# A change to a kernel

A Trainium2 kernel in Tile for eight cores. Each change is traced through the code before it is run; then its result is given, and at the end why.

## The inputs

From the reference program:

~~~python
D_MODEL = 1024
BATCH = 1
SEQ = 1024
DEPTH = 1
GRID_W = 64
N_HEADS = 8
N_KV_HEADS = 2
HEAD_DIM = 64
ROPE_THETA = 10000.0
Q_BLOCK = 128
SSD_D_INNER = 1024
SSD_HEAD_DIM = 64
SSD_N_HEADS = SSD_D_INNER // SSD_HEAD_DIM
SSD_GROUPS = 2
SSD_HEADS_PER_GROUP = SSD_N_HEADS // SSD_GROUPS
SSD_D_STATE = 128
SSD_CONV_W = 5
SSD_CHUNK = 128
PEER_HEADS = 8
PEER_N_KEYS = 128
PEER_N_EXPERTS = PEER_N_KEYS * PEER_N_KEYS
PEER_D_QUERY = 256
PEER_D_HALF = PEER_D_QUERY // 2
PEER_TOPK = 16
PEER_TOKEN_BLOCK = 128
N_BRANCH = 2
EPS = 1e-6
ATT_Q_W = N_HEADS * HEAD_DIM
ATT_KV_W = N_KV_HEADS * HEAD_DIM
SSD_XBC_W = SSD_D_INNER + 2 * SSD_GROUPS * SSD_D_STATE
GATE_W = N_BRANCH * D_MODEL
IN_W = ATT_Q_W + 2 * ATT_KV_W + SSD_D_INNER + SSD_XBC_W + 2 * SSD_N_HEADS + GATE_W
kernel_name = 'hybrid_gqa_ssd_peer_encoder_block'
~~~

The reference program's inputs, by name, type and shape, before any split over the cores:

~~~text
x: bfloat16 [1, 1024, 1024]
c: bfloat16 [1, 1024]
ada_w: bfloat16 [1, 1024, 6144]
ada_b: bfloat16 [1, 6144]
norm1_w: bfloat16 [1, 1024]
w_in: bfloat16 [1, 1024, 5408]
q_gain: bfloat16 [1, 64]
k_gain: bfloat16 [1, 64]
conv_w: bfloat16 [1, 5, 1536]
conv_b: bfloat16 [1, 1536]
dt_bias_f: bfloat16 [1, 16]
dt_bias_b: bfloat16 [1, 16]
a_log_f: bfloat16 [1, 16]
a_log_b: bfloat16 [1, 16]
d_skip: bfloat16 [1, 16]
ssd_norm_w: bfloat16 [1, 1024]
w_attn_up: bfloat16 [1, 512, 1024]
w_ssd_up: bfloat16 [1, 1024, 1024]
w_out: bfloat16 [1, 1024, 1024]
norm2_w: bfloat16 [1, 1024]
peer_w_query: bfloat16 [1, 1024, 2048]
peer_keys1: bfloat16 [1, 8, 128, 128]
peer_keys2: bfloat16 [1, 8, 128, 128]
peer_u: bfloat16 [1, 16384, 1024]
peer_v: bfloat16 [1, 16384, 1024]
final_norm_w: bfloat16 [1024]
~~~

## The kernel

This version passes the check below. Parts that the changes do not touch are left out, as marked.

~~~python
import math
import ml_dtypes
import numpy as np
import concourse.bass as bass
import concourse.tile as tile
from concourse import mybir
F32 = mybir.dt.float32
BF = mybir.dt.bfloat16
I32 = mybir.dt.int32
AF = mybir.ActivationFunctionType
AL = mybir.AluOpType
AX = mybir.AxisListType
RG = [list(range(8))]
SHARD = ("core_a", "core_b", "hbm")
EPS = 1e-6
T = 16
NP = 8
def input_shard_spec():
    return {
        "ada_w": (None, None, SHARD),
        "ada_b": (None, SHARD),
        "peer_u": (None, SHARD, None),
        "peer_v": (None, SHARD, None),
    }
def _constants():
    i = np.arange(128)
    ident = np.eye(128)
    le = (i[:, None] <= i[None, :]).astype(np.float64)
    ge = (i[:, None] >= i[None, :]).astype(np.float64)
    gt = (i[:, None] > i[None, :]).astype(np.float64)
    lt = (i[:, None] < i[None, :]).astype(np.float64)
    ones = np.ones((128, 128))
    mean = np.full((128, 128), 1.0 / 1024)
    blk = np.zeros((128, 1024))
    for r in range(8):
        blk[64 + r, r * 128:(r + 1) * 128] = 1.0
    cb = np.concatenate([ident, le, ge, gt, lt, ones, mean, blk], axis=1).astype(ml_dtypes.bfloat16)
    inv = 10000.0 ** (-np.arange(0, 32, 2) / 32.0)
    tb = np.zeros((128, 2, 9, 16))
    for j in range(9):
        pos = 2 * j + i // 64 if j < 8 else i % 64
        ang = pos[:, None] * inv[None, :]
        tb[:, 0, j], tb[:, 1, j] = np.cos(ang), np.sin(ang)
    cf = tb.reshape(128, 288).astype(np.float32)
    code = [a * 16 + b for a, b in _pairs()]
    ci = np.concatenate([np.tile(i[None, :], (128, 1)), np.tile(np.array(code)[None, :], (128, 1))], axis=1).astype(np.int32)
    return cb, cf, ci
def _pairs():
    out = []
    for a, nb in ((0, 16), (1, 8), (2, 5), (3, 4), (4, 3)):
        out += [(a, b) for b in range(nb)]
    for a in (5, 6, 7):
        out += [(a, 0), (a, 1)]
    for a in range(8, 16):
        out += [(a, 0)]
    return out
def kernel(tc, ins, outs):
    _body(tc, ins, outs)
def _body(tc, ins, outs, dbg=None):
    nc = tc.nc
    V, S, G, PE, SP = nc.vector, nc.scalar, nc.gpsimd, nc.tensor, nc.sync
# ... lines 62 to 67 left out
    t_ci = nc.inline_tensor(cin, name="c_i32")
    def bc(ap, shape):
        return ap.to_broadcast(list(shape))
    def dump(name, ap):
        if dbg is not None:
            dbg(name, ap)
    from contextlib import ExitStack
    es = ExitStack()
    A = es.enter_context(tc.sbuf_pool(name="pA", bufs=1))
    U = es.enter_context(tc.sbuf_pool(name="pU", bufs=1))
    ps = es.enter_context(tc.psum_pool(name="ps", bufs=1))
    def big(dt=F32, w=1024):
        return ps.tile([128, w], dt, tag="big", bufs=3, name="big")
    def sm(dt=F32, w=512):
        return ps.tile([128, w], dt, tag="sm", bufs=2, name="sm")
    cb = A.tile([128, 1920], BF, name="cb")
    ci = A.tile([128, 178], I32, name="ci")
    ident = cb[:, 0:128]
    le, ge, gt, lt = (cb[:, 128 * k:128 * k + 128] for k in (1, 2, 3, 4))
    onesb, meanb = cb[:, 640:768], cb[:, 768:896]
    identf = A.tile([128, 128], F32, name="identf")
    onesf = A.tile([128, 128], F32, name="onesf")
    gltf = A.tile([128, 256], F32, name="gltf")
    vecT = A.tile([128, 64], F32, name="vecT")
    modT = A.tile([128, 48], F32, name="modT")
    uT = A.tile([128, 8, 2048], BF, name="uT")
    keysT = A.tile([128, 16, 128], BF, name="keysT")
    iox = A.tile([128, 128, T // 2], BF, name="iox")
    g2d = A.tile([128, 8, 128], BF, name="g2d")
    io16 = A.tile([128, 16, 16], BF, name="io16")
    unw = A.tile([128, 2048], BF, name="unw")
    unb = [unw[:, 0:1024], unw[:, 1024:2048]]
    r4b = [A.tile([128, 2048], BF, name=f"r4{i}") for i in range(2)]
    cnt = [0, 0]
    def un_tile():
        cnt[0] += 1
        return unb[cnt[0] % 2]
    def r4_tile():
        cnt[1] += 1
        return r4b[cnt[1] % 2]
    half = A.tile([128, 128], F32, name="half")
    Ub = U.tile([128, 24576], BF, name="Ub")
    def uview(off, n, a):
        return Ub[:, off // 2:off // 2 + n].rearrange("p (a b) -> p a b", a=a)
    def uf32(i):
        return Ub[:, 2048 * i:2048 * i + 2048].bitcast(F32)
    wau, wsu, wo = (uview(16384 * k, 8192, 8) for k in range(3))
    mid = ExitStack()
    M = mid.enter_context(tc.sbuf_pool(name="pM", bufs=1))
    b1 = ExitStack()
    B1 = b1.enter_context(tc.sbuf_pool(name="pB1", bufs=1))
    vst = B1.tile([64, 128], BF, name="vst")
    vst2 = B1.tile([32, 128], BF, name="vst2")
# ... lines 121 to 130 left out
        S.dma_start(out=vst[r0:r0 + 8, :], in_=ins[nm][0, :].rearrange("(a b) -> a b", b=128))
    S.dma_start(out=vst[32:38, :], in_=ins["ada_b"][0, :].rearrange("(a b) -> a b", b=128))
# ... lines 133 to 139 left out
    w_tm, w_xbc, w_z, w_g = w_all[:, :, 0:196], w_all[:, :, 196:580], w_all[:, :, 580:708], w_all[:, :, 708:964]
    ws_ = B1.tile([128, 8, 964], BF, name="ws_")
    wlo = B1.tile([128, 8, 128], BF, name="wlo")
    def wload(c0, col, w):
        SP.dma_start(out=w_all[:, :, c0:c0 + w], in_=ins["w_in"][0, :, bass.ds(col, w)].rearrange("(k p) c -> p k c", p=128))
    with nc.allow_non_contiguous_dma(reason="small columns"):
# ... lines 146 to 153 left out
        cf = B1.tile([128, 288], F32, name="cf")
        S.dma_start(out=cf[:], in_=t_cf[:, :])
        dtpar = M.tile([128, 10], BF, name="dtpar")
        gb = M.tile([128, 2, 64], BF, name="gb")
# ... lines 158 to 162 left out
    with nc.allow_non_contiguous_dma(reason="small columns"):
# ... lines 164 to 168 left out
    S.dma_start(out=ci[:], in_=t_ci[:, :])
# ... lines 170 to 173 left out
    cT = B1.tile([128, 8], F32, name="cT")
    S.activation(cT[:], pv0[:, 0:8], AF.Silu)
    chl = B1.tile([128, 8, 2], BF, name="chl")
# ... lines 177 to 181 left out
    n1, n2, sn = vecT[:, 8:16], vecT[:, 16:24], vecT[:, 24:32]
# ... lines 183 to 190 left out
    mymod = B1.tile([128, 6], F32, name="mymod")
# ... lines 192 to 199 left out
    a1 = A.tile([128, 8], F32, name="a1")
    a2 = A.tile([128, 8], F32, name="a2")
    g1h = A.tile([128, 8], F32, name="g1h")
    shl = B1.tile([128, 8, 2], BF, name="shl")
    V.scalar_tensor_tensor(a1[:], sc1, 1.0, n1, op0=AL.add, op1=AL.mult)
    V.scalar_tensor_tensor(a2[:], sc2, 1.0, n2, op0=AL.add, op1=AL.mult)
    V.tensor_scalar(g1h[:], g1, 0.5, None, op0=AL.mult)
    V.tensor_copy(shl[:, :, 0], sh1)
    V.tensor_tensor(shl[:, :, 1], sh1, shl[:, :, 0], op=AL.subtract)
    dump("modT", modT[:])
    hT = B1.tile([128, 8, 1024], BF, name="hT")
    ssq = B1.tile([128, 8], F32, name="ssq")
    rst = M.tile([128, 8], F32, name="rst")
    junk = Ub[:, 14336:15360]
    for t in range(8):
        S.activation(junk, xs_[t], AF.Square, accum_out=ssq[:, t:t + 1])
        pt = big(BF, 2048)
        for k in range(8):
            PE.transpose(pt[:, k * 128:(k + 1) * 128], xs_[t][:, k * 128:(k + 1) * 128], ident)
        V.tensor_copy(hT[:, :, t * 128:(t + 1) * 128], pt[:, 0:1024].rearrange("p (k s) -> p k s", k=8))
    V.tensor_scalar(rst[:], ssq[:], 1.0 / 1024, EPS, op0=AL.mult, op1=AL.add)
    G.tensor_tensor(rst[:], rst[:], half[:, 0:8], op=AL.pow)
    for k in range(8):
        S.activation(ws_[:, k, 0:196], w_tm[:, k, :], AF.Copy, scale=a1[:, k:k + 1])
        V.scalar_tensor_tensor(wlo[:, k, :], w_tm[:, k, 0:128], a1[:, k:k + 1], ws_[:, k, 0:128], op0=AL.mult, op1=AL.subtract)
    for k in range(8):
        V.tensor_scalar(ws_[:, k, 196:964], w_all[:, k, 196:964], a1[:, k:k + 1], None, op0=AL.mult)
    pbt = sm()
    for k in range(8):
        for e in range(2):
            PE.matmul(pbt[:, 0:196], bc(shl[:, k, e:e + 1], [128, 128]), w_tm[:, k, :], start=(k == 0 and e == 0), stop=(k == 7 and e == 1))
    btok = B1.tile([128, 196], F32, name="btok")
    V.tensor_copy(btok[:], pbt[:, 0:196])
    pbc = sm()
    for j in range(6):
        for k in range(8):
            PE.matmul(pbc[:, 2 * j:2 * j + 2], w_all[:, k, 196 + 128 * j:324 + 128 * j], shl[:, k, :], start=(k == 0), stop=(k == 7))
    bcol = B1.tile([128, 8], F32, name="bcol")
    V.tensor_reduce(bcol[:, 0:6], pbc[:, 0:12].rearrange("p (j e) -> p j e", e=2), axis=AX.X, op=AL.add)
    V.tensor_scalar(bcol[:, 4:6], bcol[:, 4:6], 0.5, None, op0=AL.mult)
    dgx = Ub[:, 11264:13312].bitcast(F32).rearrange("p (a b) -> p a b", a=8)
    rstb = B1.tile([128, 1024], F32, name="rstb")
    for t in range(8):
        S.activation(dgx[:, t, :], identf[:], AF.Copy, scale=rst[:, t:t + 1])
    p = big()
    for t in range(8):
        PE.matmul(p[:, t * 128:(t + 1) * 128], onesf[:], dgx[:, t, :], start=True, stop=True)
    S.copy(rstb[:], p[:])
    cosg = B1.tile([128, 8, 2, 2, 2, 16], F32, name="cosg")
    sing = B1.tile([128, 8, 2, 2, 2, 16], F32, name="sing")
    gbf = B1.tile([128, 2, 2, 2, 2, 16], F32, name="gbf")
    gv0 = gb[:].rearrange("p q (r h c) -> p q r h c", r=2, h=2)
    for q_, f_ in ((0, 0.125), (1, 1.0)):
        V.tensor_scalar(gbf[:, 0, q_], gv0[:, q_], f_, None, op0=AL.mult)
        V.tensor_scalar(gbf[:, 1, q_, :, 0, :], gv0[:, q_, :, 1, :], -f_, None, op0=AL.mult)
        V.tensor_scalar(gbf[:, 1, q_, :, 1, :], gv0[:, q_, :, 0, :], f_, None, op0=AL.mult)
    cfv = cf[:].rearrange("p (x j c) -> p x j c", x=2, j=9)
    for x, dst in enumerate((cosg, sing)):
        for q_ in range(2):
            for hf in range(2):
                G.tensor_tensor(dst[:, :, q_, 0, hf, :], cfv[:, x, 0:8, :], bc(gbf[:, x, q_, 0, hf, :].unsqueeze(1), [128, 8, 16]), op=AL.mult)
                G.tensor_tensor(dst[:, :, q_, 1, hf, :], bc(cfv[:, x, 8:9, :], [128, 8, 16]), bc(gbf[:, x, q_, 1, hf, :].unsqueeze(1), [128, 8, 16]), op=AL.mult)
    pv2 = sm(BF, 1024)
    PE.transpose(pv2[:, 0:18], vst2[0:18, :], cb[0:18, 0:18])
    V.tensor_copy(vecT[:, 38:56], pv2[:, 0:18])
    cwd = B1.tile([128, 15, 128], BF, name="cwd")
    knat = []
    for k, nm in enumerate(("peer_keys1", "peer_keys2")):
        kn = un_tile()
        SP.dma_start(out=kn[:].rearrange("p (h d) -> p h d", h=8), in_=ins[nm][0].rearrange("h k d -> k h d"))
        knat.append(kn)
    tok = M.tile([128, 8, 196], F32, name="tok")
    for tp in range(4):
        p = sm()
        for j in range(2):
            t = 2 * tp + j
            for k in range(8):
                two = [(0, 196, ws_[:, k, 0:196]), (0, 128, wlo[:, k, :])]
                for i, (c0, c1, w) in enumerate(two if k < 7 else two[::-1]):
                    PE.matmul(p[:, j * 196 + c0:j * 196 + c1], hT[:, k, t * 128:(t + 1) * 128], w, start=(k == 0 and i == 0), stop=(k == 7 and i == 1), skip_group_check=True)
            V.scalar_tensor_tensor(tok[:, t, :], p[:, j * 196:(j + 1) * 196], rst[:, t:t + 1], btok[:], op0=AL.mult, op1=AL.add)
    dump("tok", tok[:].rearrange("p a b -> p (a b)"))
    def proj(j, dst, func, scale=1.0):
        p = big()
        for k in range(8):
            for n in range(2):
                PE.matmul(p[:, n * 512:(n + 1) * 512], ws_[:, k, 196 + 128 * j:324 + 128 * j], hT[:, k, n * 512:(n + 1) * 512], start=(k == 0), stop=(k == 7))
        pf = uf32(j % 2)
        V.tensor_tensor(pf, p[:], rstb[:], op=AL.mult)
        src = pf
        if len(dst.shape) == 3:
            src = src.rearrange("p (s t) -> p s t", s=8)
        S.activation(dst, src, func, bias=bcol[:, j:j + 1], scale=scale)
    def transpose_u(lo, hi):
        for et in range(lo, hi):
            un = un_tile()
            SP.dma_start(out=un[:], in_=ins["peer_u"][0, et * 128:(et + 1) * 128, :])
            p = ps.tile([128, 2048], BF, tag="big", bufs=3, name="pu")[:, 0:1024]
            for k in range(8):
                PE.transpose(p[:, k * 128:(k + 1) * 128], un[:, k * 128:(k + 1) * 128], ident)
            (S.copy if et % 2 else V.tensor_copy)(uT[:, :, et * 128:(et + 1) * 128], p.rearrange("p (k e) -> p k e", k=8))
    raw = []
    for k in range(3):
        r = B1.tile([128, 1028], BF, name=f"raw{k}")
# ... lines 304 to 307 left out
    for s_ in range(2):
        pt = big(BF, 2048)
        for k in range(8):
            PE.transpose(pt[:, k * 128:(k + 1) * 128], knat[s_][:, k * 128:(k + 1) * 128], ident)
        V.tensor_copy(keysT[:].rearrange("p (h s) k -> p h s k", s=2)[:, :, s_, :], pt[:, 0:1024].rearrange("p (k s) -> p k s", k=8))
    dskd = M.tile([128, 128], BF, name="dskd")
    G.tensor_tensor(cwd[:], bc(ident.unsqueeze(1), [128, 15, 128]), bc(vecT[:, 38:53].unsqueeze(2), [128, 15, 128]), op=AL.mult)
    dskf = M.tile([128, 2], F32, name="dskf")
    V.tensor_copy(dskf[:], dtpar[:, 8:10])
    for h in range(2):
        hp = slice(64 * h, 64 * h + 64)
        V.tensor_scalar(dskd[hp, :], ident[hp, :], dskf[hp, h:h + 1], None, op0=AL.mult)
    xbc = []
    for k in range(3):
        p = big()
        for tap in range(5):
            for n in range(2):
                PE.matmul(p[:, n * 512:(n + 1) * 512], cwd[:, 5 * k + tap, :], raw[k][:, n * 512 + tap:n * 512 + tap + 512], start=(tap == 0), stop=(tap == 4))
        r = M.tile([128, 1024], BF, name=f"xbc{k}")
        S.activation(r[:], p[:], AF.Silu, bias=vecT[:, 53 + k:54 + k])
        xbc.append(r)
        transpose_u(2 * k, 2 * k + 2)
# ... lines 330 to 332 left out
    rqk = B1.tile([128, 16], F32, name="rqk")
    qn = uf32(3).rearrange("p (a b) -> p a b", a=8)
    t2 = dgx
    q0 = B1.tile([128, 8, 2, 64], BF, name="q0")
    QA, KA, KB, QB = (M.tile([128, 1024], BF, name=nm) for nm in ("QA", "KA", "KB", "QB"))
    for th in range(2):
# ... lines 339 to 361 left out
        for x, dst in enumerate((QA, KA, KB)):
            p = ps.tile([128, 1024], BF, tag="sm", bufs=2, name="pq")
# ... lines 364 to 368 left out
    vaug = M.tile([128, 8, 72], BF, name="vaug")
    V.memset(vaug[:, :, 64:72], 1.0)
    V.tensor_copy(vaug[:, :, 0:64], tok[:, :, 128:192])
    dtr = M.tile([128, 8, 4], F32, name="dtr")
    dab = M.tile([128, 8, 4], F32, name="dab")
    dt = M.tile([128, 8, 4], F32, name="dt")
    Adt = M.tile([128, 8, 4], F32, name="Adt")
    Adb = M.tile([128, 8, 4], BF, name="Adb")
    Ah = M.tile([128, 4], F32, name="Ah")
# ... lines 378 to 391 left out
    dec = M.tile([128, 64], F32, name="dec")
    S.activation(dec[:], pd[:, 0:64], AF.Exp)
    dtd = M.tile([128, 2, 8, 2], F32, name="dtd")
    for d in range(2):
        V.tensor_tensor(dtd[:, d], dt[:, :, 2 * d:2 * d + 2], dec[:, 16 * d:16 * d + 16].rearrange("p (c h) -> p c h", h=2), op=AL.mult)
    decj = M.tile([128, 8, 4], F32, name="decj")
    tot = dec[:, 32:64].rearrange("p (c h) -> p c h", h=4)
# ... lines 399 to 401 left out
    Xt = M.tile([128, 8, 128], BF, name="Xt")
    Bt = M.tile([128, 8, 128], BF, name="Bt")
    for k, (srcT, dst) in enumerate(((xsT, Xt), (BT, Bt))):
        p = big(BF, 2048)
        for c in range(8):
            PE.transpose(p[:, c * 128:(c + 1) * 128], srcT[:, c * 128:(c + 1) * 128], ident)
        (V.tensor_copy if k == 0 else S.copy)(dst[:], p[:, 0:1024].rearrange("p (c n) -> p c n", c=8))
    Xd = M.tile([128, 8, 2, 128], BF, name="Xd")
    Xv = Xt[:].rearrange("p c (h q) -> p c h q", h=2)
    for d in range(2):
        V.tensor_tensor(Xd[:, :, d, :].rearrange("p c (h q) -> p c h q", h=2), Xv, bc(dt[:, :, 2 * d:2 * d + 2].unsqueeze(3), [128, 8, 2, 64]), op=AL.mult)
    zs = M.tile([128, 1024], BF, name="zs")
    proj(3, zs[:], AF.Silu)
    gts = M.tile([128, 8, 2, 128], BF, name="gts")
    for k in range(2):
# ... lines 417 to 423 left out
    SP.dma_start(out=wau[0:64], in_=ins["w_attn_up"][0].rearrange("(h p) c -> p h c", p=64))
    SP.dma_start(out=wsu, in_=ins["w_ssd_up"][0].rearrange("(k p) c -> p k c", p=128))
    SP.dma_start(out=wo, in_=ins["w_out"][0].rearrange("(k p) c -> p k c", p=128))
    M2s = ExitStack()
    M2 = M2s.enter_context(tc.sbuf_pool(name="pM2", bufs=1))
    G.tensor_tensor(g2d[:], bc(ident.unsqueeze(1), [128, 8, 128]), bc(g2.unsqueeze(2), [128, 8, 128]), op=AL.mult)
    for k in range(8):
        G.tensor_scalar(wsu[:, k, :], wsu[:, k, :], sn[:, k:k + 1], 0.0, op0=AL.mult, op1=AL.add)
    Xe = M2.tile([128, 8, 2, 128], BF, name="Xe")
    for d in range(2):
        G.tensor_tensor(Xe[:, :, d, :].rearrange("p c (h q) -> p c h q", h=2), Xv, bc(dtd[:, d].unsqueeze(3), [128, 8, 2, 64]), op=AL.mult)
    transpose_u(6, 8)
    Sb = M2.tile([128, 8, 256], BF, name="Sb")
    Sf = M2.tile([128, 256], F32, name="Sf")
    pst = []
    for q in range(2):
        p = big()
        for jj in range(4):
            j = 4 * q + jj
            if j == 7:
                continue
            for d in range(2):
                c = j if d == 0 else 7 - j
                PE.matmul(p[:, jj * 256 + d * 128:jj * 256 + d * 128 + 128], Bt[:, c, :], Xe[:, c, d, :], start=True, stop=True)
        for jj in range(4):
            j = 4 * q + jj
# ... lines 450 to 459 left out
    DL = M2.tile([128, 2, 8, 2, 128], BF, tag="dm", bufs=1, name="DL")
    for d, mk in enumerate((gt, lt)):
        V.tensor_tensor(DL[:, d].rearrange("p c h s -> p (c h) s"), bc(mk.unsqueeze(1), [128, 16, 128]), bc(Adt2(M2, V, Adb, d).unsqueeze(2), [128, 16, 128]), op=AL.mult)
    E = M2.tile([128, 8, 2, 128], BF, name="E")
# ... lines 464 to 471 left out
    CB = M2.tile([128, 2, 8, 128], BF, name="CB")
    p = big()
    for c in range(8):
        PE.matmul(p[:, c * 128:(c + 1) * 128], BT[:, c * 128:(c + 1) * 128], CT[:, c * 128:(c + 1) * 128], start=True, stop=True)
    for d, mk in enumerate((le, ge)):
        V.tensor_tensor(CB[:, d], p[:].rearrange("p (c l) -> p c l", c=8), bc(mk.unsqueeze(1), [128, 8, 128]), op=AL.mult)
    Mm = M2.tile([128, 8, 2, 2, 128], BF, tag="dm", bufs=1, name="Mm")
    for h in range(2):
# ... lines 480 to 482 left out
    CE = M2.tile([128, 4, 1024], BF, name="CE")
    for x in range(4):
        d = x // 2
        p = big()
        for c in range(8):
            PE.matmul(p[:, c * 128:(c + 1) * 128], bc(Adb[:, c, x:x + 1], [128, 128]), (le, ge)[d], start=True, stop=True)
        S.activation(CE[:, x, :], p[:], AF.Exp)
        (V if x % 2 else G).tensor_tensor(CE[:, x, :], CE[:, x, :], CT[:], op=AL.mult)
    nmx = M2.tile([128, 8], F32, name="nmx")
    nmb = M2.tile([128, 8], BF, name="nmb")
    for i in range(8):
        p = big()
        for n in range(2):
            PE.matmul(p[:, n * 512:(n + 1) * 512], QA[:, i * 128:(i + 1) * 128], KA[:, n * 512:(n + 1) * 512], start=True, stop=False)
        for n in range(2):
            PE.matmul(p[:, n * 512:(n + 1) * 512], QB[0:64, i * 128:(i + 1) * 128], KB[0:64, n * 512:(n + 1) * 512], start=False, stop=True)
        V.tensor_reduce(nmx[:, i:i + 1], p[:], axis=AX.X, op=AL.max)
    V.tensor_scalar(nmb[:], nmx[:], -1.0, None, op0=AL.mult)
    transpose_u(14, 16)
    py = big()
    for n in range(2):
        PE.matmul(py[:, n * 512:(n + 1) * 512], dskd[:], xsT[:, n * 512:(n + 1) * 512], start=True, stop=False, skip_group_check=True)
    for c in range(8):
        for h in range(2):
            o = py[h * 64:(h + 1) * 64, c * 128:(c + 1) * 128]
            hs = slice(h * 64, (h + 1) * 64)
            mm = [(Xd[:, c, 0, hs], Mm[:, c, h, 0, :]), (Xd[:, c, 1, hs], Mm[:, c, h, 1, :])]
            if c > 0:
                mm.append((Sb[:, c, hs], CE[:, h, c * 128:(c + 1) * 128]))
            if c < 7:
                mm.append((Sb[:, 7 - c, 128 + h * 64:128 + (h + 1) * 64], CE[:, 2 + h, c * 128:(c + 1) * 128]))
            for i, (l, r) in enumerate(mm):
                PE.matmul(o, l, r, start=False, stop=(i == len(mm) - 1), skip_group_check=True)
    yR = r4_tile()
    yY = yR[:, 0:1024].rearrange("p (r t) -> p r t", r=8)
    yA = yR[0:64, 1024:2048].rearrange("p (r t) -> p r t", r=8)
    def a2a(dst, src):
        with tc.collective(replica_groups=RG, shared_outs=[dst], sems=1) as cc:
            (rv,) = cc.sems
            inc = cc.remote_dma_broadcast_einops(dst, src, remote_sem=rv, rearrange="R p S f -> S p R f")
            cc.wait_inc(rv, inc, acquire=[dst])
    payY = M2.tile([128, 8, 128], BF, name="payY")
    V.tensor_tensor(payY[:], py[:].rearrange("p (s t) -> p s t", s=8), zs[:].rearrange("p (s t) -> p s t", s=8), op=AL.mult)
    a2a(yY, payY[:])
    p = sm(BF, 1024)
    PE.transpose(p[64:72, 0:128], nmb[:], ident)
    V.tensor_tensor(QB[64:72, :].rearrange("p (a b) -> p a b", a=8), cb[64:72, 896:1920].rearrange("p (a b) -> p a b", a=8), bc(p[64:72, 0:128].unsqueeze(1), [8, 8, 128]), op=AL.mult)
    PT = [M2.tile([128, 2, 1024], BF, name=f"PT{i}") for i in range(4)]
    for kt in range(8):
        p = big()
        for n in range(2):
            PE.matmul(p[:, n * 512:(n + 1) * 512], KA[:, kt * 128:(kt + 1) * 128], QA[:, n * 512:(n + 1) * 512], start=True, stop=False)
        for n in range(2):
            PE.matmul(p[:, n * 512:(n + 1) * 512], KB[0:72, kt * 128:(kt + 1) * 128], QB[0:72, n * 512:(n + 1) * 512], start=False, stop=True)
        S.activation(PT[kt // 2][:, kt % 2, :], p[:], AF.Exp)
    po = big()
    for i in range(8):
        for kt in range(8):
            PE.matmul(po[:, i * 128:i * 128 + 65], PT[kt // 2][:, kt % 2, i * 128:(i + 1) * 128], vaug[:, kt, 0:65], start=(kt == 0), stop=(kt == 7))
    pov = po[:].rearrange("p (i c) -> p i c", i=8)
    rin = M2.tile([128, 8], F32, name="rin")
    V.reciprocal(rin[:], pov[:, :, 64])
    at = M2.tile([128, 8, 64], BF, name="at")
    V.tensor_tensor(at[:], pov[:, :, 0:64], bc(rin[:].unsqueeze(2), [128, 8, 64]), op=AL.mult)
    p = big(BF, 2048)
    for i in range(8):
        PE.transpose(p[0:64, i * 128:(i + 1) * 128], at[:, i, :], ident)
    payA = M2.tile([64, 8, 128], BF, name="payA")
    S.copy(payA[:], p[0:64, 0:1024].rearrange("p (s t) -> p s t", s=8))
    a2a(yA, payA[:])
    M2s.close()
    mid.close()
    D = es.enter_context(tc.sbuf_pool(name="pD", bufs=1, reuse_waits="tile"))
    X = es.enter_context(tc.sbuf_pool(name="pX", bufs=1, reuse_waits="tile"))
    Xb = X.tile([128, 16384], BF, name="Xb")
    wq = Xb[:].rearrange("p (a b) -> p a b", a=8)
    SP.dma_start(out=wq, in_=ins["peer_w_query"][0].rearrange("(k p) c -> p k c", p=128))
    x1T = D.tile([128, 8, 128], F32, name="x1T")
    h2o = D.tile([128, 8, 128], BF, name="h2o")
    gwT = D.tile([128, 3, 128], BF, name="gwT")
    h2T = D.tile([128, 8, 8, 128], BF, name="h2T")
    ssf = D.tile([128, 4], F32, name="ssf")
    rf = D.tile([128, 1], F32, name="rf")
    m3 = ExitStack()
    M = m3.enter_context(tc.sbuf_pool(name="pM3", bufs=1, reuse_waits="tile"))
    xown = M.tile([128, 1024], BF, name="xown")
    SP.dma_start(out=xown[:], in_=ins["x"][0, bass.ds(pid * 128, 128), :])
    pt = big(BF, 2048)
    for k in range(8):
        PE.transpose(pt[:, k * 128:(k + 1) * 128], xown[:, k * 128:(k + 1) * 128], ident)
    V.tensor_copy(x1T[:], pt[:, 0:1024].rearrange("p (k s) -> p k s", k=8))
    def row_scale(pr, sq_, dst):
        for k in range(8):
            PE.matmul(pr[:, 0:1], sq_[:, k, :], meanb[:, 0:1], start=(k == 0), stop=(k == 7))
        col = M.tile([128, 1], F32, name="col")
        dgc = M.tile([128, 128], F32, name="dgc")
        V.tensor_scalar(col[:], pr[:, 0:1], EPS, None, op0=AL.add)
        G.tensor_tensor(col[:], col[:], half[:, 0:1], op=AL.pow)
        V.tensor_scalar(dgc[:], identf[:], col[:], None, op0=AL.mult)
        PE.matmul(pr[:, 128:256], onesf[:], dgc[:], start=True, stop=True)
        V.tensor_copy(dst[:], pr[:, 128:256])
    sqy = M.tile([128, 8, 128], BF, name="sqy")
    V.tensor_tensor(sqy[:], yY, yY, op=AL.mult)
    pr = sm()
    rs2 = M.tile([128, 128], F32, name="rs2")
    row_scale(pr, sqy, rs2)
    p1 = [sm(), sm()]
    for d in range(8):
        for k in range(8):
            PE.matmul(p1[d // 4][:, d % 4 * 128:d % 4 * 128 + 128], wsu[:, k, d * 128:(d + 1) * 128], yY[:, k, :], start=(k == 0), stop=(k == 7))
    p0 = big()
    for d in range(8):
        for h in range(8):
            PE.matmul(p0[:, d * 128:(d + 1) * 128], wau[0:64, h, d * 128:(d + 1) * 128], yA[:, h, :], start=(h == 0), stop=(h == 7))
    ma = M.tile([128, 8, 128], F32, name="ma")
    mb = M.tile([128, 8, 128], F32, name="mb")
    mg = M.tile([128, 8, 128], BF, name="mg")
    V.scalar_tensor_tensor(mb[:], gR[:, :, 1, :], 1.0, bc(rs2[:].unsqueeze(1), [128, 8, 128]), op0=AL.add, op1=AL.mult)
    for q in range(2):
        dq = slice(4 * q, 4 * q + 4)
        V.tensor_tensor(mb[:, dq], mb[:, dq], p1[q][:].rearrange("p (a b) -> p a b", a=4), op=AL.mult)
    for q in range(2):
        dq = slice(4 * q, 4 * q + 4)
        V.scalar_tensor_tensor(ma[:, dq], gR[:, dq, 0, :], 1.0, p0[:, 512 * q:512 * q + 512].rearrange("p (a b) -> p a b", a=4), op0=AL.add, op1=AL.mult)
        V.tensor_tensor(mg[:, dq], ma[:, dq], mb[:, dq], op=AL.add)
    sq1 = M.tile([128, 8, 128], BF, name="sq1")
    for q in range(2):
        pm2 = sm()
        for x in range(4):
            d = 4 * q + x
            for k in range(8):
                PE.matmul(pm2[:, x * 128:(x + 1) * 128], wo[:, k, d * 128:(d + 1) * 128], mg[:, k, :], start=(k == 0), stop=(k == 7))
        for x in range(4):
            d = 4 * q + x
            V.scalar_tensor_tensor(x1T[:, d, :], pm2[:, x * 128:(x + 1) * 128], g1h[:, d:d + 1], x1T[:, d, :], op0=AL.mult, op1=AL.add)
        S.activation(sq1[:, 4 * q:4 * q + 4], x1T[:, 4 * q:4 * q + 4], AF.Square)
    dump("x1T", x1T[:].rearrange("p a b -> p (a b)"))
    pr = sm()
    rs3 = M.tile([128, 128], F32, name="rs3")
    row_scale(pr, sq1, rs3)
    hn = M.tile([128, 8, 128], F32, name="hn")
    V.tensor_tensor(hn[:], x1T[:], bc(rs3[:].unsqueeze(1), [128, 8, 128]), op=AL.mult)
    for d in range(8):
        if d % 2:
            S.activation(h2o[:, d, :], hn[:, d, :], AF.Identity, bias=sh2[:, d:d + 1], scale=a2[:, d:d + 1])
        else:
            V.tensor_scalar(h2o[:, d, :], hn[:, d, :], a2[:, d:d + 1], sh2[:, d:d + 1], op0=AL.mult, op1=AL.add)
    dump("h2o", h2o[:].rearrange("p a b -> p (a b)"))
    m3.close()
# ... lines 632 to 636 left out
    R = rs.enter_context(tc.sbuf_pool(name="pR", bufs=1, reuse_waits="tile"))
    qTq = R.tile([128, 16, 128], BF, name="qTq")
# ... lines 639 to 645 left out
    sc = R.tile([128, 16, 128], F32, name="sc")
# ... lines 647 to 653 left out
    v16 = R.tile([128, 16, 16], F32, name="v16")
# ... lines 655 to 658 left out
    ixi = R.tile([128, 16, 16], I32, name="ixi")
    ixb = R.tile([128, 16, 16], BF, name="ixb")
    V.tensor_scalar(ixi[:], v16[:].bitcast(I32), 127, None, op0=AL.bitwise_and)
    V.tensor_copy(ixb[:], ixi[:])
    ixe = R.tile([128, 2, 8, 16, 16], BF, name="ixe")
    for s_ in range(2):
        S.copy(ixe[:, s_], bc(ixb[:].rearrange("p (h s) k -> p h s k", s=2)[:, :, s_, :].unsqueeze(3), [128, 8, 16, 16]))
    cand = R.tile([128, 8, 50], F32, name="cand")
# ... lines 667 to 676 left out
    s16 = R.tile([128, 8, 16], F32, name="s16")
# ... lines 678 to 681 left out
    ab = R.tile([128, 2, 8, 16], I32, name="ab")
    abb = R.tile([128, 2, 8, 16], BF, name="abb")
# ... lines 684 to 686 left out
    ge_ = R.tile([128, 8, 16], F32, name="ge_")
    gz = R.tile([128, 8], F32, name="gz")
# ... lines 689 to 692 left out
    gw = R.tile([128, 3, 128], BF, name="gw")
    V.tensor_tensor(gw[:, 2, :].rearrange("p (h k) -> p h k", h=8), ge_[:], bc(gz[:].unsqueeze(2), [128, 8, 16]), op=AL.mult)
    eq = R.tile([128, 8, 16, 16], BF, name="eq")
# ... lines 696 to 711 left out
    VP = es.enter_context(tc.sbuf_pool(name="pV", bufs=1, reuse_waits="tile"))
    vt = VP.tile([128, 16, 1024], BF, name="vt")
    oh = ExitStack()
    OH = oh.enter_context(tc.sbuf_pool(name="pOH", bufs=3, reuse_waits="tile"))
    wbuf = [r4b[0][:], r4b[1][:], unw[:], keysT[:].rearrange("p a b -> p (a b)")]
    def build(j):
        ws = wbuf[j % 4].rearrange("p (i t) -> p i t", t=T)
        for hf in range(2):
            o1 = OH.tile([128, 128, T // 2], BF, name="o1")
            o2 = OH.tile([128, 128, T // 2], BF, name="o2")
            t0 = j * T + hf * (T // 2)
            ts_ = slice(t0, t0 + T // 2)
            V.tensor_tensor(o1[:], iox[:], bc(gwT[:, 0, ts_].unsqueeze(1), [128, 128, T // 2]), op=AL.is_equal)
            (G if (2 * j + hf) % 3 == 2 else V).tensor_tensor(o1[:], o1[:], bc(gwT[:, 2, ts_].unsqueeze(1), [128, 128, T // 2]), op=AL.mult)
            V.tensor_tensor(o2[:], iox[:], bc(gwT[:, 1, ts_].unsqueeze(1), [128, 128, T // 2]), op=AL.is_equal)
            for q in range(2):
                p = sm()
                for x in range(4):
                    PE.matmul(p[:, x * 128:(x + 1) * 128], o2[:, :, q * 4 + x], o1[:, :, q * 4 + x], start=True, stop=True)
                S.copy(ws[:, :, hf * 8 + q * 4:hf * 8 + q * 4 + 4], p[:].rearrange("p (t i) -> p i t", t=4))
        with tc.collective(replica_groups=RG, shared_outs=[Wr[j]], sems=1) as cc:
            (rv,) = cc.sems
            inc = cc.remote_dma_broadcast_einops(Wr[j], ws.rearrange("p (s i) t -> p s (i t)", s=8), remote_sem=rv, rearrange="R p S f -> S p R f")
            cc.wait_inc(rv, inc, acquire=[Wr[j]])
    def part(j0, j1):
        return Gt[:, :, j0 * 128:j1 * 128]
    def acts(j0, j1):
        for e in range(16):
            p = ps.tile([128, 512], F32, tag="big", bufs=3, name="pa")[:, 0:128 * (j1 - j0)]
            for k in range(8):
                PE.matmul(p, uT[:, k, e * 128:(e + 1) * 128], h2T[:, :, k, j0 * T:j1 * T], start=(k == 0), stop=(k == 7))
            S.activation(part(j0, j1)[:, e, :], p, AF.Gelu_apprx_tanh)
    def weigh(j0, j1):
        gv = part(j0, j1).rearrange("p i (r t) -> p i r t", r=8)
        for j in range(j0, j1):
            gj = gv[:, :, :, (j - j0) * T:(j - j0 + 1) * T]
            V.tensor_tensor(gj, gj, Wr[j].rearrange("p r (i t) -> p i r t", t=T), op=AL.mult)
    def vload():
        for q in range(4):
            SP.dma_start(out=vt[:, q * 4:q * 4 + 4, :], in_=ins["peer_v"][0, q * 512:(q + 1) * 512, :].rearrange("(k p) c -> p k c", p=128))
    fa = h2T[:].rearrange("p r k t -> p r (k t)")
    rcs = {}
    def pv_(j0, j1, d0, n):
        nt = (j1 - j0) * T
        sd = r4_tile()[:, 0:8 * nt * n].rearrange("p (r d t) -> p r d t", r=8, d=n)
        for x in range(n):
            p = ps.tile([128, 512], F32, tag="big", bufs=3, name="po2")[:, 0:8 * nt]
            for e in range(16):
                PE.matmul(p, vt[:, e, (d0 + x) * 128:(d0 + x + 1) * 128], part(j0, j1)[:, e, :], start=(e == 0), stop=(e == 15))
            S.copy(sd[:, :, x, :], p.rearrange("p (r t) -> p r t", r=8))
        rc = uview(32768 + 2048 * j0 + 16 * nt * d0, 8 * nt * n, 8)
        a2a(rc, sd.rearrange("p r d t -> p r (d t)"))
        rcs[j0, d0] = rc.rearrange("p r (d t) -> p r d t", d=n)
    def total(j0, j1, d0, n, gi):
        hs = slice(j0 * T, j1 * T)
        rcv = rcs[j0, d0]
        p = sm()
        for x in range(n):
            for r in range(8):
                PE.matmul(p[hs, x * 128:(x + 1) * 128], rcv[:, r, x, :], g2d[:, d0 + x, :], start=(r == 0), stop=(r == 7))
        cs = slice(d0 * 128, (d0 + n) * 128)
        V.tensor_tensor(y2[hs, cs], p[hs, 0:128 * n], x1k[hs, cs], op=AL.add)
        jk = un_tile()
        S.activation(jk[hs, 0:128 * n], y2[hs, cs], AF.Square, accum_out=ssf[hs, gi:gi + 1])
    def final(j0, j1, ng):
        hs = slice(j0 * T, j1 * T)
        V.tensor_reduce(rf[hs], ssf[hs, 0:ng], axis=AX.X, op=AL.add)
        V.tensor_scalar(rf[hs], rf[hs], 1.0 / 1024, EPS, op0=AL.mult, op1=AL.add)
        G.tensor_tensor(rf[hs], rf[hs], half[hs, 0:1], op=AL.pow)
        for q in range(2):
            fin = un_tile()[hs, 0:512]
            qs = slice(q * 512, (q + 1) * 512)
            V.scalar_tensor_tensor(fin, y2[hs, qs], rf[hs, 0:1], fnbc[hs, qs], op0=AL.mult, op1=AL.mult)
            with tc.collective(replica_groups=RG, shared_outs=[fa[hs, :, qs]], sems=1) as cc:
                (rv,) = cc.sems
                inc = cc.remote_dma_broadcast_einops(fa[hs, :, qs], fin, remote_sem=rv, repeat="R p f -> S p R f")
                cc.wait_inc(rv, inc, acquire=[fa[hs, :, qs]])
            SP.dma_start(out=out[0, :, qs].rearrange("(r p) f -> p r f", p=128)[hs], in_=fa[hs, :, qs])
    for j in range(4):
        build(j)
    vload()
    acts(0, 4)
    build(4)
    weigh(0, 4)
    for j in range(5, 8):
        build(j)
    acts(4, 8)
    oh.close()
    Z = es.enter_context(tc.sbuf_pool(name="pZ", bufs=1, reuse_waits="tile"))
    fnbc = Z.tile([128, 1024], BF, name="fnbc")
    SP.dma_start(out=fnbc[:], in_=bc(ins["final_norm_w"][:].unsqueeze(0), [128, 1024]))
    y2 = Z.tile([128, 1024], F32, name="y2")
    x1k = Z.tile([128, 1024], F32, name="x1k")
    p = big()
    for d in range(8):
        PE.transpose(p[:, d * 128:(d + 1) * 128], x1T[:, d, :], identf[:])
    V.tensor_copy(x1k[:], p[:])
    pv_(0, 4, 0, 4)
    weigh(4, 8)
    pv_(0, 4, 4, 4)
    total(0, 4, 0, 4, 0)
    pv_(4, 8, 0, 4)
    total(0, 4, 4, 4, 1)
    final(0, 4, 2)
    pv_(4, 8, 4, 2)
    total(4, 8, 0, 4, 0)
    pv_(4, 8, 6, 2)
    total(4, 8, 4, 2, 1)
    total(4, 8, 6, 2, 2)
    final(4, 8, 3)
    es.close()
def Adt2(pool, V, Adb, d):
    t = pool.tile([128, 16], BF, name=f"adc{d}")
    V.tensor_copy(t[:].rearrange("p (c h) -> p c h", h=2), Adb[:, :, 2 * d:2 * d + 2])
    return t[:]
~~~

## The check

Each version is built for the chip and then run in the instruction-level simulator with its race detector on. The run must end, and the outputs must be finite and agree with the reference within bounds. A version can fail by a data race, a semaphore race, a deadlock, NaN or inf, wrong values, a read of memory that it has not written, or a refusal by the build. The simulator fills memory that was never written with NaN and refuses most reads of bytes that still belong to an earlier tile. Tile gives a tile its slot at its first write; tiles of one tag take their slots in the order in which the code first writes them, while other ready work may be reordered; a deadlock over slots is found when the kernel is built.

## Change 1, to the kernel above

~~~diff
--- before.py
+++ after.py
@@ -31,10 +31,7 @@
     lt = (i[:, None] < i[None, :]).astype(np.float64)
     ones = np.ones((128, 128))
     mean = np.full((128, 128), 1.0 / 1024)
-    blk = np.zeros((128, 1024))
-    for r in range(8):
-        blk[64 + r, r * 128:(r + 1) * 128] = 1.0
-    cb = np.concatenate([ident, le, ge, gt, lt, ones, mean, blk], axis=1).astype(ml_dtypes.bfloat16)
+    cb = np.concatenate([ident, le, ge, gt, lt, ones, mean], axis=1).astype(ml_dtypes.bfloat16)
     inv = 10000.0 ** (-np.arange(0, 32, 2) / 32.0)
     tb = np.zeros((128, 2, 9, 16))
     for j in range(9):
@@ -80,7 +77,7 @@
         return ps.tile([128, w], dt, tag="big", bufs=3, name="big")
     def sm(dt=F32, w=512):
         return ps.tile([128, w], dt, tag="sm", bufs=2, name="sm")
-    cb = A.tile([128, 1920], BF, name="cb")
+    cb = A.tile([128, 896], BF, name="cb")
     ci = A.tile([128, 178], I32, name="ci")
     ident = cb[:, 0:128]
     le, ge, gt, lt = (cb[:, 128 * k:128 * k + 128] for k in (1, 2, 3, 4))
@@ -88,6 +85,7 @@
     identf = A.tile([128, 128], F32, name="identf")
     onesf = A.tile([128, 128], F32, name="onesf")
     gltf = A.tile([128, 256], F32, name="gltf")
+    rs2 = A.tile([128, 128], F32, name="rs2")
     vecT = A.tile([128, 64], F32, name="vecT")
     modT = A.tile([128, 48], F32, name="modT")
     uT = A.tile([128, 8, 2048], BF, name="uT")
@@ -210,7 +208,7 @@
     hT = B1.tile([128, 8, 1024], BF, name="hT")
     ssq = B1.tile([128, 8], F32, name="ssq")
     rst = M.tile([128, 8], F32, name="rst")
-    junk = Ub[:, 14336:15360]
+    junk = Ub[:, 15360:16384]
     for t in range(8):
         S.activation(junk, xs_[t], AF.Square, accum_out=ssq[:, t:t + 1])
         pt = big(BF, 2048)
@@ -220,7 +218,7 @@
     V.tensor_scalar(rst[:], ssq[:], 1.0 / 1024, EPS, op0=AL.mult, op1=AL.add)
     G.tensor_tensor(rst[:], rst[:], half[:, 0:8], op=AL.pow)
     for k in range(8):
-        S.activation(ws_[:, k, 0:196], w_tm[:, k, :], AF.Copy, scale=a1[:, k:k + 1])
+        V.tensor_scalar(ws_[:, k, 0:196], w_tm[:, k, :], a1[:, k:k + 1], None, op0=AL.mult)
         V.scalar_tensor_tensor(wlo[:, k, :], w_tm[:, k, 0:128], a1[:, k:k + 1], ws_[:, k, 0:128], op0=AL.mult, op1=AL.subtract)
     for k in range(8):
         V.tensor_scalar(ws_[:, k, 196:964], w_all[:, k, 196:964], a1[:, k:k + 1], None, op0=AL.mult)
@@ -262,7 +260,7 @@
     pv2 = sm(BF, 1024)
     PE.transpose(pv2[:, 0:18], vst2[0:18, :], cb[0:18, 0:18])
     V.tensor_copy(vecT[:, 38:56], pv2[:, 0:18])
-    cwd = B1.tile([128, 15, 128], BF, name="cwd")
+    cwd = Ub[:, 13312:15232].rearrange("p (a b) -> p a b", a=15)
     knat = []
     for k, nm in enumerate(("peer_keys1", "peer_keys2")):
         kn = un_tile()
@@ -311,7 +309,7 @@
             PE.transpose(pt[:, k * 128:(k + 1) * 128], knat[s_][:, k * 128:(k + 1) * 128], ident)
         V.tensor_copy(keysT[:].rearrange("p (h s) k -> p h s k", s=2)[:, :, s_, :], pt[:, 0:1024].rearrange("p (k s) -> p k s", k=8))
     dskd = M.tile([128, 128], BF, name="dskd")
-    G.tensor_tensor(cwd[:], bc(ident.unsqueeze(1), [128, 15, 128]), bc(vecT[:, 38:53].unsqueeze(2), [128, 15, 128]), op=AL.mult)
+    G.tensor_tensor(cwd, bc(ident.unsqueeze(1), [128, 15, 128]), bc(vecT[:, 38:53].unsqueeze(2), [128, 15, 128]), op=AL.mult)
     dskf = M.tile([128, 2], F32, name="dskf")
     V.tensor_copy(dskf[:], dtpar[:, 8:10])
     for h in range(2):
@@ -407,9 +405,11 @@
             PE.transpose(p[:, c * 128:(c + 1) * 128], srcT[:, c * 128:(c + 1) * 128], ident)
         (V.tensor_copy if k == 0 else S.copy)(dst[:], p[:, 0:1024].rearrange("p (c n) -> p c n", c=8))
     Xd = M.tile([128, 8, 2, 128], BF, name="Xd")
+    Xe = M.tile([128, 8, 2, 128], BF, name="Xe")
     Xv = Xt[:].rearrange("p c (h q) -> p c h q", h=2)
     for d in range(2):
         V.tensor_tensor(Xd[:, :, d, :].rearrange("p c (h q) -> p c h q", h=2), Xv, bc(dt[:, :, 2 * d:2 * d + 2].unsqueeze(3), [128, 8, 2, 64]), op=AL.mult)
+        G.tensor_tensor(Xe[:, :, d, :].rearrange("p c (h q) -> p c h q", h=2), Xv, bc(dtd[:, d].unsqueeze(3), [128, 8, 2, 64]), op=AL.mult)
     zs = M.tile([128, 1024], BF, name="zs")
     proj(3, zs[:], AF.Silu)
     gts = M.tile([128, 8, 2, 128], BF, name="gts")
@@ -427,11 +427,6 @@
     M2s = ExitStack()
     M2 = M2s.enter_context(tc.sbuf_pool(name="pM2", bufs=1))
     G.tensor_tensor(g2d[:], bc(ident.unsqueeze(1), [128, 8, 128]), bc(g2.unsqueeze(2), [128, 8, 128]), op=AL.mult)
-    for k in range(8):
-        G.tensor_scalar(wsu[:, k, :], wsu[:, k, :], sn[:, k:k + 1], 0.0, op0=AL.mult, op1=AL.add)
-    Xe = M2.tile([128, 8, 2, 128], BF, name="Xe")
-    for d in range(2):
-        G.tensor_tensor(Xe[:, :, d, :].rearrange("p c (h q) -> p c h q", h=2), Xv, bc(dtd[:, d].unsqueeze(3), [128, 8, 2, 64]), op=AL.mult)
     transpose_u(6, 8)
     Sb = M2.tile([128, 8, 256], BF, name="Sb")
     Sf = M2.tile([128, 256], F32, name="Sf")
@@ -488,17 +483,9 @@
             PE.matmul(p[:, c * 128:(c + 1) * 128], bc(Adb[:, c, x:x + 1], [128, 128]), (le, ge)[d], start=True, stop=True)
         S.activation(CE[:, x, :], p[:], AF.Exp)
         (V if x % 2 else G).tensor_tensor(CE[:, x, :], CE[:, x, :], CT[:], op=AL.mult)
-    nmx = M2.tile([128, 8], F32, name="nmx")
-    nmb = M2.tile([128, 8], BF, name="nmb")
-    for i in range(8):
-        p = big()
-        for n in range(2):
-            PE.matmul(p[:, n * 512:(n + 1) * 512], QA[:, i * 128:(i + 1) * 128], KA[:, n * 512:(n + 1) * 512], start=True, stop=False)
-        for n in range(2):
-            PE.matmul(p[:, n * 512:(n + 1) * 512], QB[0:64, i * 128:(i + 1) * 128], KB[0:64, n * 512:(n + 1) * 512], start=False, stop=True)
-        V.tensor_reduce(nmx[:, i:i + 1], p[:], axis=AX.X, op=AL.max)
-    V.tensor_scalar(nmb[:], nmx[:], -1.0, None, op0=AL.mult)
     transpose_u(14, 16)
+    for k in range(8):
+        G.tensor_scalar(wsu[:, k, :], wsu[:, k, :], sn[:, k:k + 1], 0.0, op0=AL.mult, op1=AL.add)
     py = big()
     for n in range(2):
         PE.matmul(py[:, n * 512:(n + 1) * 512], dskd[:], xsT[:, n * 512:(n + 1) * 512], start=True, stop=False, skip_group_check=True)
@@ -524,26 +511,44 @@
     payY = M2.tile([128, 8, 128], BF, name="payY")
     V.tensor_tensor(payY[:], py[:].rearrange("p (s t) -> p s t", s=8), zs[:].rearrange("p (s t) -> p s t", s=8), op=AL.mult)
     a2a(yY, payY[:])
-    p = sm(BF, 1024)
-    PE.transpose(p[64:72, 0:128], nmb[:], ident)
-    V.tensor_tensor(QB[64:72, :].rearrange("p (a b) -> p a b", a=8), cb[64:72, 896:1920].rearrange("p (a b) -> p a b", a=8), bc(p[64:72, 0:128].unsqueeze(1), [8, 8, 128]), op=AL.mult)
-    PT = [M2.tile([128, 2, 1024], BF, name=f"PT{i}") for i in range(4)]
-    for kt in range(8):
+    def row_scale(pool, pr, sq_, dst):
+        for k in range(8):
+            PE.matmul(pr[:, 0:1], sq_[:, k, :], meanb[:, 0:1], start=(k == 0), stop=(k == 7))
+        col = pool.tile([128, 1], F32, name="col")
+        dgc = pool.tile([128, 128], F32, name="dgc")
+        V.tensor_scalar(col[:], pr[:, 0:1], EPS, None, op0=AL.add)
+        G.tensor_tensor(col[:], col[:], half[:, 0:1], op=AL.pow)
+        V.tensor_scalar(dgc[:], identf[:], col[:], None, op0=AL.mult)
+        PE.matmul(pr[:, 128:256], onesf[:], dgc[:], start=True, stop=True)
+        V.tensor_copy(dst[:], pr[:, 128:256])
+    sqy = M2.tile([128, 8, 128], BF, name="sqy")
+    V.tensor_tensor(sqy[:], yY, yY, op=AL.mult)
+    pr = sm()
+    row_scale(M2, pr, sqy, rs2)
+    nmx = M2.tile([128, 8], F32, name="nmx")
+    nmn = M2.tile([128, 8], F32, name="nmn")
+    rin = M2.tile([128, 8], F32, name="rin")
+    at = M2.tile([128, 8, 64], BF, name="at")
+    Pq = [M2.tile([128, 1024], BF, name=f"Pq{i}") for i in range(2)]
+    PT = [M2.tile([128, 1024], BF, name=f"PT{i}") for i in range(2)]
+    for i in range(8):
         p = big()
         for n in range(2):
-            PE.matmul(p[:, n * 512:(n + 1) * 512], KA[:, kt * 128:(kt + 1) * 128], QA[:, n * 512:(n + 1) * 512], start=True, stop=False)
+            PE.matmul(p[:, n * 512:(n + 1) * 512], QA[:, i * 128:(i + 1) * 128], KA[:, n * 512:(n + 1) * 512], start=True, stop=False)
         for n in range(2):
-            PE.matmul(p[:, n * 512:(n + 1) * 512], KB[0:72, kt * 128:(kt + 1) * 128], QB[0:72, n * 512:(n + 1) * 512], start=False, stop=True)
-        S.activation(PT[kt // 2][:, kt % 2, :], p[:], AF.Exp)
-    po = big()
-    for i in range(8):
+            PE.matmul(p[:, n * 512:(n + 1) * 512], QB[0:64, i * 128:(i + 1) * 128], KB[0:64, n * 512:(n + 1) * 512], start=False, stop=True)
+        V.tensor_reduce(nmx[:, i:i + 1], p[:], axis=AX.X, op=AL.max)
+        V.tensor_scalar(nmn[:, i:i + 1], nmx[:, i:i + 1], -1.0, None, op0=AL.mult)
+        S.activation(Pq[i % 2][:], p[:], AF.Exp, bias=nmn[:, i:i + 1])
+        pT = big(BF, 2048)
         for kt in range(8):
-            PE.matmul(po[:, i * 128:i * 128 + 65], PT[kt // 2][:, kt % 2, i * 128:(i + 1) * 128], vaug[:, kt, 0:65], start=(kt == 0), stop=(kt == 7))
-    pov = po[:].rearrange("p (i c) -> p i c", i=8)
-    rin = M2.tile([128, 8], F32, name="rin")
-    V.reciprocal(rin[:], pov[:, :, 64])
-    at = M2.tile([128, 8, 64], BF, name="at")
-    V.tensor_tensor(at[:], pov[:, :, 0:64], bc(rin[:].unsqueeze(2), [128, 8, 64]), op=AL.mult)
+            PE.transpose(pT[:, kt * 128:(kt + 1) * 128], Pq[i % 2][:, kt * 128:(kt + 1) * 128], ident)
+        (S.copy if i % 2 else V.tensor_copy)(PT[i % 2][:], pT[:, 0:1024])
+        po = sm()
+        for kt in range(8):
+            PE.matmul(po[:, 0:65], PT[i % 2][:, kt * 128:(kt + 1) * 128], vaug[:, kt, 0:65], start=(kt == 0), stop=(kt == 7))
+        V.reciprocal(rin[:, i:i + 1], po[:, 64:65])
+        V.tensor_scalar(at[:, i, :], po[:, 0:64], rin[:, i:i + 1], None, op0=AL.mult)
     p = big(BF, 2048)
     for i in range(8):
         PE.transpose(p[0:64, i * 128:(i + 1) * 128], at[:, i, :], ident)
@@ -571,21 +576,6 @@
     for k in range(8):
         PE.transpose(pt[:, k * 128:(k + 1) * 128], xown[:, k * 128:(k + 1) * 128], ident)
     V.tensor_copy(x1T[:], pt[:, 0:1024].rearrange("p (k s) -> p k s", k=8))
-    def row_scale(pr, sq_, dst):
-        for k in range(8):
-            PE.matmul(pr[:, 0:1], sq_[:, k, :], meanb[:, 0:1], start=(k == 0), stop=(k == 7))
-        col = M.tile([128, 1], F32, name="col")
-        dgc = M.tile([128, 128], F32, name="dgc")
-        V.tensor_scalar(col[:], pr[:, 0:1], EPS, None, op0=AL.add)
-        G.tensor_tensor(col[:], col[:], half[:, 0:1], op=AL.pow)
-        V.tensor_scalar(dgc[:], identf[:], col[:], None, op0=AL.mult)
-        PE.matmul(pr[:, 128:256], onesf[:], dgc[:], start=True, stop=True)
-        V.tensor_copy(dst[:], pr[:, 128:256])
-    sqy = M.tile([128, 8, 128], BF, name="sqy")
-    V.tensor_tensor(sqy[:], yY, yY, op=AL.mult)
-    pr = sm()
-    rs2 = M.tile([128, 128], F32, name="rs2")
-    row_scale(pr, sqy, rs2)
     p1 = [sm(), sm()]
     for d in range(8):
         for k in range(8):
@@ -619,7 +609,7 @@
     dump("x1T", x1T[:].rearrange("p a b -> p (a b)"))
     pr = sm()
     rs3 = M.tile([128, 128], F32, name="rs3")
-    row_scale(pr, sq1, rs3)
+    row_scale(M, pr, sq1, rs3)
     hn = M.tile([128, 8, 128], F32, name="hn")
     V.tensor_tensor(hn[:], x1T[:], bc(rs3[:].unsqueeze(1), [128, 8, 128]), op=AL.mult)
     for d in range(8):
@@ -766,9 +756,15 @@
         hs = slice(j0 * T, j1 * T)
         rcv = rcs[j0, d0]
         p = sm()
-        for x in range(n):
-            for r in range(8):
-                PE.matmul(p[hs, x * 128:(x + 1) * 128], rcv[:, r, x, :], g2d[:, d0 + x, :], start=(r == 0), stop=(r == 7))
+        if j0 == 0:
+            sb = Z.tile([128, 4, 64], BF, name=f"sb{gi}")
+            V.tensor_reduce(sb[:], rcv.rearrange("p r d t -> p d t r"), axis=AX.X, op=AL.add)
+            for x in range(n):
+                PE.matmul(p[hs, x * 128:(x + 1) * 128], sb[:, x, :], g2d[:, d0 + x, :], start=True, stop=True)
+        else:
+            for x in range(n):
+                for r in range(8):
+                    PE.matmul(p[hs, x * 128:(x + 1) * 128], rcv[:, r, x, :], g2d[:, d0 + x, :], start=(r == 0), stop=(r == 7))
         cs = slice(d0 * 128, (d0 + n) * 128)
         V.tensor_tensor(y2[hs, cs], p[hs, 0:128 * n], x1k[hs, cs], op=AL.add)
         jk = un_tile()
@@ -795,7 +791,8 @@
     weigh(0, 4)
     for j in range(5, 8):
         build(j)
-    acts(4, 8)
+    acts(4, 6)
+    acts(6, 8)
     oh.close()
     Z = es.enter_context(tc.sbuf_pool(name="pZ", bufs=1, reuse_waits="tile"))
     fnbc = Z.tile([128, 1024], BF, name="fnbc")
@@ -807,18 +804,22 @@
         PE.transpose(p[:, d * 128:(d + 1) * 128], x1T[:, d, :], identf[:])
     V.tensor_copy(x1k[:], p[:])
     pv_(0, 4, 0, 4)
-    weigh(4, 8)
+    weigh(4, 6)
+    weigh(6, 8)
     pv_(0, 4, 4, 4)
     total(0, 4, 0, 4, 0)
-    pv_(4, 8, 0, 4)
+    pv_(4, 6, 0, 4)
     total(0, 4, 4, 4, 1)
     final(0, 4, 2)
-    pv_(4, 8, 4, 2)
-    total(4, 8, 0, 4, 0)
-    pv_(4, 8, 6, 2)
-    total(4, 8, 4, 2, 1)
-    total(4, 8, 6, 2, 2)
-    final(4, 8, 3)
+    pv_(4, 6, 4, 4)
+    total(4, 6, 0, 4, 0)
+    pv_(6, 8, 0, 4)
+    total(4, 6, 4, 4, 1)
+    final(4, 6, 2)
+    pv_(6, 8, 4, 4)
+    total(6, 8, 0, 4, 0)
+    total(6, 8, 4, 4, 1)
+    final(6, 8, 2)
     es.close()
 def Adt2(pool, V, Adb, d):
     t = pool.tile([128, 16], BF, name=f"adc{d}")
~~~

### Trace

1. The diff, in order:
   - `blk` goes; `cb` shrinks from 1920 to 896 columns.
   - `rs2` moves to pool A.
   - `junk` moves to `Ub[:, 15360:16384]`.
   - The `ws_` scaling goes from ScalarE to VectorE.
   - `cwd` becomes `Ub[:, 13312:15232]`.
   - `Xe` moves from M2 to M, with its writes.
   - The `wsu` scaling moves later.
   - The row maximum, exp and attention become one loop over query blocks, with `Pq`, `PT`, `po` per block.
   - `row_scale` takes a pool, and its `sqy` call moves before attention.
   - `total` gets a VectorE pre-sum into bf16 `sb` when `j0 == 0`.
   - Tokens 64..127 are split into groups (4,6) and (6,8).

2. Constants. The printed reader of columns 896:1920 was the `QB[64:72]` product, and that line is removed. Slices up to `meanb` end at 896, so they fit. The loop now contracts only `QB[0:64]` with `KB[0:64]`, so rows 64..71 are no longer needed. The load of `cb` is left out.

3. `Ub` views, in elements: `dgx` is 11264..13312, `cwd` 13312..15232, `junk` 15360..16384. They do not overlap. `uf32(0)`, `uf32(1)` and `uf32(3)` cover 0..4096 and 6144..8192. Could `wsu` (8192..16384) arrive over a live `cwd`? Its DMA is written after the convolution's last `cwd` read and is on the same tile, so the tracked WAR edge holds it. Left-out users of `Ub` cannot be judged.

4. Scaling on VectorE. `w_tm[:, k, :]` is multiplied by the `[128,1]` F32 scalar `a1[:, k:k+1]`, the same product as before. `wlo` reads `ws_` next on the same engine; the Trainium skill's VectorE page warns that this order alone does not make the read safe, and the tracked RAW dependence supplies the semaphore.

5. Space. While B1 is open, A changes by -2048 + 512, M by +4096 and B1 by -3840, a net of -1280 bytes. In M2, `Xe` leaves (4096), four `PT` tiles of 4096 become two of 2048 plus two `Pq` of 2048, and `sqy` adds 2048: a decrease. Z gains two `sb` tiles of 512 bytes, while A is 1536 smaller. No growth at any of these points.

6. `Xe` now reads `Xv` and `dtd`. `Xt` is copied in the loop above and `dtd` is written earlier, so both exist. `wsu` is scaled after its DMA and before `p1` reads it; its operands are SBUF, legal for GpSimd.

7. Is `yY` read before it arrives? `a2a(yY, payY[:])` ends in `cc.wait_inc(rv, inc, acquire=[dst])`, and `sqy` follows. Every core sends `payY` without needing `sqy`, so no cycle across cores appears. `yA` lands in columns 1024:2048 of the same tile, disjoint from `yY`. `rs2` in A is written before `mb` reads it.

8. `row_scale` in PSUM: `pr[:, 0:1]` accumulates eight products, `col` reads it, then `pr[:, 128:256]` is written with start=True in the same bank. By the Trainium skill's PSUM page that clears bits and leaves data, and `col` is consumed by then because `dgc` depends on it.

9. Attention loop. `big` has three slots of two banks and `sm` two slots of one, eight banks in all. At i=0, `p` takes slot 0 and `pT` slot 1; at i=1, slots 2 and 0, where slot 0 waits for the maximum and exp of i=0; at i=7 the order is unchanged. No iteration needs a tile of a later one to release a slot. `nmn[:, i]` is written before the exp, so exponents are at most about zero. `Pq` has queries on partitions; the transposes put keys there, bf16 into bf16 PSUM. `po[:, 0:65]` sums eight key tiles; column 64 is the denominator through the ones in `vaug`, at least about 1. `at[:, i, :]` is complete for all eight blocks before its transposes.

10. Token groups. `acts(4, 6)` has 16 × 8 × 32 = 256-column outputs and reads `h2T[..., 64:96]`; `weigh` views r=8, t=32 in the same order, with `gj` at 0:16 and 16:32. `pv_` uses sd = 8·32·4 = 1024 columns of 2048. Receive offsets in bytes: (0,0) 32768, (0,4) 36864, (4,0) 40960, (4,4) 43008, (6,0) 45056, (6,4) 47104..49152. The last ends exactly at the tile's 49152 bytes, with no overlap.

11. Partitions. `total(6, 8, ...)` writes PSUM partitions 96:128 with 32 stationary columns. The Trainium skill's TensorE page lists 0/32/64/96 as column tile starts, so this is legal there. `ssf[hs, 0:2]` is written by gi 0 and 1 before each `final`. `fa[hs, :, qs]` is overwritten only after `acts(6, 8)` has read `h2T`.

12. The pre-sum. `rcv.rearrange("p r d t -> p d t r")` puts the eight senders innermost, so axis X yields `[128, 4, 64]`, matching `sb`. `sb0` and `sb1` are separate tiles, each written before its matmul. Rounding the sum of eight once to bf16 costs about 0.4 percent of one added term. Is a bf16 output for an add legal? The DVE computes in fp32 and rounds the output. The printed add-reductions `bcol` and `rf` write F32, and no printed line around this call allows low precision. The builder's rule for it, and any permission in lines left out, cannot be settled from the printed code; this suspicion stays open.

13. Weighing. The layouts, slots, offsets and orders traced above hold. The only unsettled access in the printed code is the bf16 add-reduction into `sb`, a possible build refusal ahead of everything else. The riskiest new memory access is the early read of `yY`, closed by `cc.wait_inc(rv, inc, acquire=[dst])`. The forecast is a pass, with the refusal as the main alternative.

Verdict before the run: it passes the check (chance of passing: 56 in 100).

### Result

The version was refused by the build.

~~~text
ValueError: Not accumulating in float32! This might be a precision bug. Fix or silence `with nc.allow_low_precision(reason=...):`
~~~

## Trying a fix

Step 12 left this open and step 13 named it as the possible refusal. The message's `Not accumulating in float32!` belongs to `V.tensor_reduce(sb[:], ...)`, an add whose output `sb` is BF; `bcol` and `rf` are F32. An F32 sum followed by a separate cast supplies what is missing, without the offered silencing.

~~~diff
--- before.py
+++ after.py
@@ -758,6 +758,8 @@
         p = sm()
         if j0 == 0:
+            sf = Z.tile([128, 4, 64], F32, name="sf")
             sb = Z.tile([128, 4, 64], BF, name=f"sb{gi}")
-            V.tensor_reduce(sb[:], rcv.rearrange("p r d t -> p d t r"), axis=AX.X, op=AL.add)
+            V.tensor_reduce(sf[:], rcv.rearrange("p r d t -> p d t r"), axis=AX.X, op=AL.add)
+            V.tensor_copy(sb[:], sf[:])
             for x in range(n):
                 PE.matmul(p[hs, x * 128:(x + 1) * 128], sb[:, x, :], g2d[:, d0 + x, :], start=True, stop=True)
~~~

The add now ends in F32, and a copy does the rounding that the matmul needs. The one `sf` slot adds 1024 bytes, so Z holds 10240 + 1024 + 1024 = 12288, exactly what the closed pool `pOH` held (six tiles of 2048). The second `sf` waits only for the first copy. The build stopped early, so left-out readers of `cb` or `Ub`, or a race in the new groups, may still show. Chance of passing: 72 in 100.

The patched version passed the check.

The pass confirms that reducing into an F32 tile and rounding with a copy satisfies the builder, and that the left-out readers feared in the forecast raised no fault; the patched version was not run on a chip. The patch cures the fault for the check. It gives up one 1024-byte slot and adds two copies on VectorE, the engine that reduces anyway. No other printed add-reduction writes BF.

## Why change 1 failed

The rule is the builder's own: a `tensor_reduce` with `AL.add` whose output is not float32 is refused unless it stands under a permission for low precision, whatever the engine computes in. Before the change the eight senders' terms were added by matmuls into the F32 tile from `sm()`, so no reduction wrote bf16. In the patched version `sb` stays bf16 as the matmul's operand.

On a chip. The build refuses this version, so no program exists and nothing reaches a chip.

The trace in hindsight. Step 12 reached the right instruction and asked the right question, "Is a bf16 output for an add legal?", then left it open: "this suspicion stays open". Step 13 nevertheless forecast "a pass, with the refusal as the main alternative". The printed text did not settle it, since unprinted lines could have entered a permission on an exit stack. But no printed `with` encloses `total` or its calls, `sb` is declared `BF`, the op is `AL.add`, and both comparable add-reductions write F32, so the printed text leaned towards a refusal.

Step 5 is also loose. It counts 4096 bytes leaving M2 with `Xe`, 8192 saved among `PT` and `Pq`, and 2048 added for `sqy`, but omits the tiles `col` and `dgc` that `row_scale` now takes from M2, 4 and 512 bytes, and `nmn`, which is F32 where `nmb` was bf16. The conclusion, a decrease in M2, stands. Step 10's "16 × 8 × 32 = 256" is true only if read as sixteen outputs of 8 × 32 = 256 columns each.

To carry over. When a change adds a `tensor_reduce` with `AL.add`, for instance in place of PSUM accumulation, check the dtype of its output tile: a bf16 output outside `nc.allow_low_precision` is refused, whatever the engine computes in.
